# Regrouping the last expert additions of the mixer: token block 0 finishes on the vector engine first, then block 1 on the tensor engine, with gather order, loop lengths and norm order adapted

A Trainium2 kernel in raw Bass, reviewed for correctness before it was run.

## The reference

~~~python
import math
import jax, jax.numpy as jnp
from jax import lax
import numpy as np
D_MODEL = 2048
BATCH = 1
SEQ = 256
DEPTH = 2
CHUNK = 64
N_A = DEPTH // 2
N_B = DEPTH - N_A
CONV_WIDTH = 31
SB_HEADS = 16
SB_HEAD_DIM = D_MODEL // SB_HEADS
Q_BLOCK = 128
PEER_HEADS = 8
N_KEYS = 128
N_EXPERTS = N_KEYS * N_KEYS
PEER_TOPK = 16
D_QUERY = 256
D_QHALF = D_QUERY // 2
TOKEN_BLOCK = 128
ALPHA = (2.0 * DEPTH) ** 0.25
DEEPNORM_BETA = (8.0 * DEPTH) ** -0.25
LN_EPS = 1e-5
kernel_name = "yoco_conformer_stickbreaking_peer"
def layer_norm(x, g, b):
    xf = x.astype(jnp.float32)
    mu = jnp.mean(xf, axis=-1, keepdims=True)
    var = jnp.mean(jnp.square(xf - mu), axis=-1, keepdims=True)
    y = (xf - mu) * lax.rsqrt(var + LN_EPS)
    return (y * g + b).astype(x.dtype)
def conformer_conv(x, w_in, b_in, w_dw, b_dw, ln_g, ln_b, w_out, b_out):
    h = x @ w_in + b_in
    a, gate = jnp.split(h, 2, axis=-1)
    h = a * jax.nn.sigmoid(gate)
    h = lax.conv_general_dilated(
        h, w_dw.astype(h.dtype), window_strides=(1,), padding=[(CONV_WIDTH - 1, 0)],
        dimension_numbers=("NWC", "WIO", "NWC"), feature_group_count=D_MODEL) + b_dw
    h = layer_norm(h, ln_g, ln_b)
    h = jax.nn.swish(h)
    return h @ w_out + b_out
def split_heads(t):
    b, s, _ = t.shape
    return t.reshape(b, s, SB_HEADS, SB_HEAD_DIM).transpose(0, 2, 1, 3)
def stick_breaking_attention(q, k, v):
    seq = q.shape[2]
    scale = SB_HEAD_DIM ** -0.5
    outs = []
    for blk in range(seq // Q_BLOCK):
        t0, t1 = blk * Q_BLOCK, (blk + 1) * Q_BLOCK
        qb = q[:, :, t0:t1]
        kb = k[:, :, :t1]
        vb = v[:, :, :t1]
        z = jnp.einsum("bhtd,bhsd->bhts", qb, kb,
                       preferred_element_type=jnp.float32) * scale
        t_idx = t0 + jnp.arange(Q_BLOCK)[:, None]
        s_idx = jnp.arange(t1)[None, :]
        mask = s_idx < t_idx
        log_one_minus = jnp.where(mask, jax.nn.log_sigmoid(-z), 0.0)
        log_rest = lax.cumsum(log_one_minus, axis=3, reverse=True) - log_one_minus
        att = jnp.where(mask, jnp.exp(jax.nn.log_sigmoid(z) + log_rest), 0.0)
        outs.append(jnp.einsum("bhts,bhsd->bhtd", att.astype(vb.dtype), vb))
    return jnp.concatenate(outs, axis=2)
def peer(x, w_q, sub_keys, u_tab, v_tab):
    b, s, d = x.shape
    n_tok = b * s
    xt = x.reshape(n_tok, d)
    q = (xt @ w_q).reshape(n_tok, PEER_HEADS, 2, D_QHALF)
    sc = jnp.einsum("thcd,hckd->thck", q, sub_keys,
                    preferred_element_type=jnp.float32)
    top_s, top_i = lax.top_k(sc, PEER_TOPK)
    cand_s = (top_s[:, :, 0, :, None] + top_s[:, :, 1, None, :]).reshape(
        n_tok, PEER_HEADS, PEER_TOPK * PEER_TOPK)
    cand_e = (top_i[:, :, 0, :, None] * N_KEYS + top_i[:, :, 1, None, :]).reshape(
        n_tok, PEER_HEADS, PEER_TOPK * PEER_TOPK)
    best_s, best_j = lax.top_k(cand_s, PEER_TOPK)
    experts = jnp.take_along_axis(cand_e, best_j, axis=-1)
    gates = jax.nn.softmax(best_s, axis=-1).astype(x.dtype)
    n_blk = n_tok // TOKEN_BLOCK
    def block_fn(args):
        xb, eb, gb = args
        u = u_tab[eb]
        h = jnp.einsum("thkd,td->thk", u, xb)
        coef = gb * jax.nn.gelu(h, approximate=False)
        return jnp.einsum("thk,thkd->td", coef, v_tab[eb])
    out = lax.map(block_fn, (xt.reshape(n_blk, TOKEN_BLOCK, d),
                             experts.reshape(n_blk, TOKEN_BLOCK, PEER_HEADS, PEER_TOPK),
                             gates.reshape(n_blk, TOKEN_BLOCK, PEER_HEADS, PEER_TOPK)))
    return out.reshape(b, s, d)
def setup_inputs(seed: int = 0) -> dict:
    key = jax.random.key(seed)
    ks = jax.random.split(key, 20)
    D = D_MODEL
    f32 = jnp.float32
    nrm = lambda k, shape, scale: jax.random.normal(k, shape, f32) * scale
    return {
        "x": jax.random.normal(ks[0], (BATCH, SEQ, D), f32),
        "conv_w_in": nrm(ks[1], (N_A, D, 2 * D), D ** -0.5),
        "conv_b_in": nrm(ks[2], (N_A, 2 * D), 0.02),
        "conv_w_dw": nrm(ks[3], (N_A, CONV_WIDTH, 1, D), CONV_WIDTH ** -0.5),
        "conv_b_dw": nrm(ks[4], (N_A, D), 0.02),
        "conv_ln_g": 1.0 + nrm(ks[5], (N_A, D), 0.02),
        "conv_ln_b": nrm(ks[6], (N_A, D), 0.02),
        "conv_w_out": nrm(ks[7], (N_A, D, D), D ** -0.5 * DEEPNORM_BETA),
        "conv_b_out": nrm(ks[8], (N_A, D), 0.02),
        "attn_w_kv": jnp.concatenate([
            nrm(ks[9], (D, D), D ** -0.5),
            nrm(ks[10], (D, D), D ** -0.5 * DEEPNORM_BETA)], axis=1),
        "attn_w_q": nrm(ks[11], (N_B, D, D), D ** -0.5),
        "attn_w_o": nrm(ks[12], (N_B, D, D), D ** -0.5 * DEEPNORM_BETA),
        "peer_w_q": nrm(ks[13], (DEPTH, D, PEER_HEADS * D_QUERY), D ** -0.5),
        "peer_sub_keys": nrm(ks[14], (DEPTH, PEER_HEADS, 2, N_KEYS, D_QHALF), D_QHALF ** -0.5),
        "peer_u": nrm(ks[15], (DEPTH, N_EXPERTS, D), D ** -0.5),
        "peer_v": nrm(ks[16], (DEPTH, N_EXPERTS, D), DEEPNORM_BETA),
        "ln_g": 1.0 + nrm(ks[17], (DEPTH, 2, D), 0.02),
        "ln_b": nrm(ks[18], (DEPTH, 2, D), 0.02),
    }
def reference(x, conv_w_in, conv_b_in, conv_w_dw, conv_b_dw, conv_ln_g, conv_ln_b,
              conv_w_out, conv_b_out, attn_w_kv, attn_w_q, attn_w_o,
              peer_w_q, peer_sub_keys, peer_u, peer_v, ln_g, ln_b):
    k_shared = None
    v_shared = None
    for i in range(DEPTH):
        if i < N_A:
            y = conformer_conv(x, conv_w_in[i], conv_b_in[i], conv_w_dw[i], conv_b_dw[i],
                               conv_ln_g[i], conv_ln_b[i], conv_w_out[i], conv_b_out[i])
        else:
            j = i - N_A
            q = split_heads(x @ attn_w_q[j])
            o = stick_breaking_attention(q, k_shared, v_shared)
            b, _, s, _ = o.shape
            y = o.transpose(0, 2, 1, 3).reshape(b, s, D_MODEL) @ attn_w_o[j]
        x = layer_norm(ALPHA * x + y, ln_g[i, 0], ln_b[i, 0])
        x = layer_norm(ALPHA * x + peer(x, peer_w_q[i], peer_sub_keys[i], peer_u[i], peer_v[i]),
                       ln_g[i, 1], ln_b[i, 1])
        if i == N_A - 1:
            kv = x @ attn_w_kv
            k_part, v_part = jnp.split(kv, 2, axis=-1)
            k_shared = split_heads(k_part)
            v_shared = split_heads(v_part)
    return x
_drawn_inputs = setup_inputs
def setup_inputs(seed=0):
    import zlib
    import numpy as np
    out = dict(_drawn_inputs(seed))
    spreads = {}
    factors = {}
    for name, (base, spread) in spreads.items():
        noise = np.random.default_rng([zlib.crc32(name.encode()), seed]).standard_normal(out[name].shape)
        drawn = base * np.exp(spread * noise) if base else spread * noise
        out[name] = __import__('jax').numpy.asarray(drawn.astype(out[name].dtype))
    for name, factor in factors.items():
        out[name] = (out[name] * factor).astype(out[name].dtype)
    return out
~~~

## The kernel before

This version passed the check below.

Parts that the change does not touch are left out, as marked.

~~~python
from contextlib import ExitStack
import concourse.bass as bass
from concourse import mybir
F32 = mybir.dt.float32
F32R = mybir.dt.float32r
U32 = mybir.dt.uint32
F8 = mybir.dt.float8e4
ALU = mybir.AluOpType
ACT = mybir.ActivationFunctionType
AX_X = mybir.AxisListType.X
P = 128
LN_EPS = 1e-5
TOPK = 16
RING = 4
U_RING = 8
TURNED = (0, 4)
G_RING = 6
D_RING = 4
BATCH = 4
SETS = 4
PAIR = 2
FIRST_ADDS = 32
OPEN_GATHERS = 48
LAST = 6
DOUBLE = 2
EARLY = 8
PLACED = 7
ROOMS = 4
LN_STEPS = 13
LN_HEAD = 9
ROUTING = (("keys", 0, 0, 1), ("pairs", 0, 0, 1), ("keys", 0, 1, 2), ("pairs", 0, 1, 2), ("part", 0, 0, 2),
           ("keys", 1, 0, 2), ("keys", 0, 2, 4), ("pairs", 0, 2, 4), ("keys", 0, 4, 6), ("pairs", 0, 4, 6), ("part", 0, 2, 4),
           ("keys", 0, 6, 8), ("pairs", 0, 6, 8), ("logits", 0, 0, 8), ("part", 0, 4, 8), ("gate", 0, 0, 8),
           ("pairs", 1, 0, 2), ("keys", 1, 2, 4), ("pairs", 1, 2, 4),
           ("keys", 1, 4, 6), ("pairs", 1, 4, 6), ("keys", 1, 6, 8), ("pairs", 1, 6, 8),
           ("part", 1, 0, 4), ("logits", 1, 0, 8), ("part", 1, 4, 8), ("gate", 1, 0, 8))
PART_STEPS = 16
PAIR_ROWS = 4
PAIR_COLS = 4
PAIRS = PAIR_ROWS * TOPK + (TOPK - PAIR_ROWS) * PAIR_COLS
PILOT = 4
CH_GROUPS = ((0, 1), (1, 4), (4, 8), (8, 12), (12, 16))
def build(nc, x, conv_w_in, conv_b_in, conv_w_dw, conv_b_dw, conv_ln_g, conv_ln_b, conv_w_out, conv_b_out,
          attn_w_kv, attn_w_q, attn_w_o, peer_w_q, peer_sub_keys, peer_u, peer_v, ln_g, ln_b, out):
    _, S, D = x.shape
    KC = D // P
    TB = S // P
    W = conv_w_dw.shape[1]
    PAD = W - 1
    HEADS = D // P
    LAYERS, PH, _, NKEY, DQ = peer_sub_keys.shape
    HC = PH * 2
    NEXP = peer_u.shape[1]
    SLOTS = PH * TOPK
    GROUPS = SLOTS // U_RING
    RING_GROUPS = TB * GROUPS - 1
    def act_sets(r):
        return 2 + r % 2
    def act_weighed(layer, r):
        return sum(act_sets(i) for i in range(ROUNDS)) * layer + sum(act_sets(i) for i in range(r))
    def pool_weighed(layer, r):
        return SETS * (ROUNDS * layer + r) - act_weighed(layer, r)
    DOTTED = [s for s in range(U_RING) if s not in TURNED]
    NT, ND = len(TURNED), len(DOTTED)
    HALF = D // 2
    TILES = TB * SLOTS
    ADDS = TILES - LAST // TB
    BATCHES = P // BATCH
    ROUNDS = P // (SETS * PAIR)
    LOOP_ADDS = TILES // G_RING // 2 * 2 * G_RING
    V_COPIES = (LOOP_ADDS - OPEN_GATHERS) // G_RING
    ALPHA = (2.0 * LAYERS) ** 0.25
    SCALE = float(P) ** -0.5
    def route_steps(kind, heads):
        return {"keys": 10 * heads, "pairs": 2 + 5 * heads, "part": PART_STEPS, "logits": 1, "gate": 3}[kind]
    def route_at(kind, tb, first):
        n = ROUTING.index(next(r for r in ROUTING if r[:3] == (kind, tb, first)))
        return sum(route_steps(r[0], r[3] - r[2]) for r in ROUTING[:n])
    def part_done(tb, first):
        return route_at("part", tb, first) + PART_STEPS
    ROUTE_STEPS = sum(route_steps(r[0], r[3] - r[2]) for r in ROUTING)
    Q = D // 512
    PANELS = 8
    assert TB == 2 and KC == 16 and Q == 4 and NKEY == P and DQ == P and HC == KC and EARLY == U_RING
    P_OUT, P_WQ = 2 * PANELS, [3 * PANELS, 8 * PANELS]
    P_K, P_V, P_Q, P_O = 4 * PANELS, 5 * PANELS, 6 * PANELS, 7 * PANELS
    HALVES = 2 * PANELS
    CHUNK_STEPS = W + 2
    def first_half(n):
        return 2 * (n - P_OUT)
    IN_HALVES = 2 * P_OUT
    U_OUT, U_WQ = first_half(P_OUT), [first_half(n) for n in P_WQ]
    U_K, U_V, U_Q, U_O = first_half(P_K), first_half(P_V), first_half(P_Q), first_half(P_O)
    TOKEN_MAJOR = (range(U_OUT, U_OUT + HALVES), range(U_V, U_V + HALVES), range(U_O, U_O + HALVES))
    with ExitStack() as ctx:
        def sb(name, shape, dt=F32):
            return ctx.enter_context(nc.sbuf_tensor(name, shape, dt))
        def sem(name):
            return ctx.enter_context(nc.semaphore(name))
        ps = ctx.enter_context(nc.psum_tensor("ps", [P, 8, 512], F32))
# ... lines 101 to 115 left out
        NB_IN = 2 * KC
# ... lines 117 to 194 left out
        AW = S + P
# ... lines 196 to 259 left out
        v_tab = peer_v.rearrange("l e (c d) -> (l e c) d", c=2)
        def panel_chan(slot):
            return ring[:, slot, :].rearrange("p (c n) -> p c n", c=KC)
        def panel_tok(slot):
            return ring[:, slot, :].rearrange("p (c n) -> p c n", c=2)
        def landed(n):
# ... lines 266 to 290 left out
            return score[:, m // (HC // 2), :, m % (HC // 2) * NKEY:(m % (HC // 2) + 1) * NKEY]
        def ring_group(layer, tb):
            return layer * RING_GROUPS + tb * GROUPS - 1
        def row_at(layer, tb):
            return (ring_group(layer, tb) + 1) * 16
        def turned_banks(h):
            return ps[:, Q + 2 * h:Q + 2 * h + 2, :].rearrange("p a (b c) -> p (a b) c", c=P)
        def add_tile(k):
            if k < 4:
                return work[:, 16384 + k * HALF:16384 + (k + 1) * HALF]
            return more_add[:, k - 4, :]
        def early_banks(n):
            return Q // 2 if n % 2 else 0
        def norm_at(n, tb):
            return (LN_STEPS - early_banks(n)) * tb
        def row_done(n, tb, q):
            return norm_at(n, tb) + LN_HEAD - early_banks(n) + q + 1
        def last_row(k):
            if k < 2:
                return last_v[:, k, :]
            return work[:, (k - 2) * HALF:(k - 1) * HALF]
        def last_weight(j):
            return work[:, 2 * HALF + j * P:2 * HALF + (j + 1) * P]
        def dense_bank(tb, q):
            return Q * tb + q
        def coef_bank(tb):
            return (Q + 2) * tb
        def mix_bank(tb, b):
            return 2 * tb + b
        def adds_by(r):
            return 2 * (r + 1) + (r + 1) % 2
        def divided(k):
            return next(7 + 2 * g for g, (first, last) in enumerate(CH_GROUPS) if first <= k < last)
        def add_sum(tb):
            return ps[:, Q * tb:Q * tb + Q // 2, :].rearrange("p a b -> p (a b)")
        def tap_at(c):
            return (c + 2) * CHUNK_STEPS if c < KC // 2 else (KC // 2 + 2) * CHUNK_STEPS + (c - KC // 2) * (CHUNK_STEPS - 1)
        block = ctx.enter_context(nc.Block())
        @block.sync
        def _(sp):
            for tb in range(TB):
                sp.dma_start(x_tok[:, tb, :], x[0, tb * P:(tb + 1) * P, :]).then_inc(x_loaded[tb], 16)
            def by_columns(w):
# ... lines 334 to 354 left out
            RT = W * KC // 4
# ... lines 356 to 382 left out
            def load_v(layer):
# ... lines 384 to 391 left out
                with sp.Fori(1, full) as i:
                    for k in range(D_RING):
                        sp.wait_ge(d_used, i * D_RING + (layer * NKEY + k + 1))
                        sp.dma_start(all_v[:, k, :], rows[bass.ds(i * (D_RING * P) + k * P, P), HALF:D]).then_inc(v_all[k], 16)
                sp.wait_ge(mix_taken, 2 + BATCHES * TB * (layer + 1))
                for k in range(D_RING):
# ... lines 398 to 403 left out
            load_v(0)
            sp.wait_ge(g_used, G_RING + ADDS - 1)
            for p in range(PANELS):
                load_split(attn_w_kv, P_K + p, p)
# ... lines 408 to 427 left out
        def _(pool):
# ... lines 429 to 453 left out
            for layer in range(LAYERS):
# ... lines 455 to 459 left out
                def issue(tile, half, s, landed_in):
                    pool.indirect_dma_start(
                        tile, None, u_tab, bass.IndirectOffsetOnAxis(ap=index_now[:, half, s:s + 1], axis=0)).then_inc(landed_in, 16)
                def gather_tile(half, s, turns, uses):
                    if s in TURNED:
                        pool.wait_ge(u_turned, turns + (2 * TURNED.index(s) + 2))
                    else:
                        pool.wait_ge(u_used, uses + (DOTTED.index(s) + 1))
                    pool.sem_inc(pool_tick, 1)
                    issue(u_tile(s), half, s, u_row[s])
                def gather_group(tb, group, half, i=None):
# ... lines 471 to 477 left out
                    for s in range(U_RING):
                        gather_tile(half, s, n * (2 * NT) if i is None else i * (4 * NT) + n * (2 * NT),
                                    n * ND if i is None else i * (2 * ND) + n * ND)
                def gather_row(tile, slot, landed_in):
                    pool.indirect_dma_start(
                        tile, None, u_tab, bass.IndirectOffsetOnAxis(ap=index[:, 0, slot:slot + 1], axis=0)).then_inc(landed_in, 16)
                def gather_early(first, last):
                    for e in range(first, last):
# ... lines 486 to 502 left out
                next_half(13)
                gather_early(7, EARLY)
                pool.wait_ge(w_split, U_WQ[layer] + HALVES - 2)
                gather_first(0, 2)
                next_half(HALVES - 1)
                pool.wait_ge(w_split, U_WQ[layer] + HALVES)
                gather_first(2, 4)
                pool.wait_ge(proj, 2 * (P_WQ[layer] + PANELS))
                gather_first(4, U_RING)
                for group in (2, 3):
                    gather_group(0, group, group % 2)
                for tb, first, group, pairs in ((0, 2, 4, 2), (0, 4, 8, 4), (1, 0, 0, 4), (1, 4, 8, 4)):
                    pool.wait_ge(route[layer], part_done(tb, first))
                    with pool.Fori(0, pairs) as i:
                        for half in range(2):
                            gather_group(tb, group + half, half, i)
                per = G_RING // TB
                opened = OPEN_GATHERS // G_RING
                copied = layer * (RING_GROUPS - 1 + V_COPIES) + RING_GROUPS - 1 - opened
                def gather_add(n):
                    pool.wait_ge(g_used, layer * ADDS + n + 1)
                    pool.indirect_dma_start(
                        add_tile(n % G_RING), None, v_tab,
                        bass.IndirectOffsetOnAxis(ap=index_v[:, n % TB, n // TB:n // TB + 1], axis=0)).then_inc(g_row[n % G_RING], 16)
                for n in range(G_RING):
                    if n == 2:
                        pool.wait_ge(h_steps, 2 + 2 * NT * RING_GROUPS * (layer + 1))
                    gather_add(n)
                pool.wait_ge(slot_taken, layer * TB + 2)
                pool.wait_ge(stored_made, (layer + 1) * BATCHES)
                for r in range(ROUNDS):
                    for m in range(act_sets(r), SETS):
                        n = r * SETS + m
                        pool.wait_ge(set_used, layer * ROUNDS * SETS + n + 1)
                        pool.tensor_tensor(out=hot_set[:, m, 0, :, :], in0=hot_8[:, n * PAIR:(n + 1) * PAIR, :],
                                           in1=by_slot[:, 1, 2, n * PAIR:(n + 1) * PAIR].unsqueeze(2).to_broadcast([P, PAIR, P]),
                                           op=ALU.mult).then_inc(set_weighed_pool, 1)
                    for n in range(adds_by(r - 1), adds_by(r)):
                        gather_add(G_RING + n)
                for n in range(G_RING + FIRST_ADDS, OPEN_GATHERS):
                    gather_add(n)
                def gather_adds(half, first_slot, count, copies, n):
                    pool.tensor_copy(index_add[:, half, :, 0:count], index_v[:, :, first_slot]).then_inc(index_copied, 1)
                    pool.wait_ge(index_copied, copies)
                    pool.sem_inc(pool_tick, 1)
                    for k in range(TB * count):
                        pool.wait_ge(g_used, n + k)
                        pool.sem_inc(pool_tick, 1)
                        pool.indirect_dma_start(
                            add_tile(k), None, v_tab,
                            bass.IndirectOffsetOnAxis(ap=index_add[:, half, k % TB, k // TB:k // TB + 1], axis=0)).then_inc(g_row[k], 16)
                with pool.Fori(opened // 2, LOOP_ADDS // (2 * G_RING)) as i:
                    for half in range(2):
# ... lines 556 to 565 left out
        def _(pe):
# ... lines 567 to 605 left out
            def split_chan(u0, taken0, n):
                with pe.Fori(0, HALVES // 8) as i:
                    for j in range(8):
# ... lines 609 to 612 left out
                        else:
                            multiply_chan_by_pass(i, u0, n)
            def split_tok(u0, hi, lo, ready, add, bank_free=None, taken=(), low_last=False):
                def multiply(k, tb):
                    for q in range(Q):
# ... lines 618 to 687 left out
            RT = W * KC // 4
# ... lines 689 to 722 left out
            pe.wait_ge(res_placed, 6)
            split_tok(U_OUT, x_hi, conv_lo, lambda k: pe.wait_ge(conv_split, k + 1), True, None, (), True)
            def peer(layer):
                turn_x(1 + 2 * layer)
# ... lines 727 to 863 left out
                for i in range(ROUNDS):
                    if i % 2 == 0:
                        n = 2 * i
                        pe.wait_ge(open_diag, layer * ROUNDS // 2 + i // 2 + 1)
                        pe.wait_ge(g_row[n % G_RING], (layer * -(-(TILES - n % G_RING) // G_RING) + n // G_RING + 1) * 16)
                        pe.wait_ge(g_used, G_RING + layer * ADDS + n)
                        for q in range(Q // 2):
                            mm = pe.matmul(ps[:, q, :], open_weight[:, i // 2 % 2, :], add_tile(n % G_RING)[:, q * 512:(q + 1) * 512],
# ... lines 872 to 876 left out
                    for q in range(Q // 2, Q):
                        residual(tb, q)
                def weigh(row, tile, tb):
                    for q in range(Q // 2, Q):
                        mm = pe.matmul(ps[:, dense_bank(tb, q), :], mix[tb][:, row, :], tile[:, q * 512 - HALF:(q + 1) * 512 - HALF],
                                       start=False, stop=True, skip_group_check=True)
                    return mm
                full = NKEY // D_RING - 1
                for i in range(full):
                    for k in range(D_RING):
                        pe.wait_ge(v_all[k], (layer * full + i + 1) * 16)
                        weigh(i * D_RING + k, all_v[:, k, :], 0)
                        weigh(i * D_RING + k, all_v[:, k, :], 1).then_inc(d_used, 1)
                for k in range(D_RING):
                    pe.wait_ge(v_last[k], (layer + 1) * 16)
                    mm = weigh(full * D_RING + k, last_row(k), 0)
                mm.then_inc(dense_sum, 1)
                for k in range(D_RING):
                    weigh(full * D_RING + k, last_row(k), 1).then_inc(d_used, 1)
                pe.wait_ge(g_used, G_RING + layer * ADDS + TILES - LAST)
                for j in range(LAST // TB):
                    n = TILES - LAST + TB * j + 1
                    pe.wait_ge(last_diag, layer * (LAST // TB) + j + 1)
                    pe.wait_ge(g_row[n % G_RING], ((layer + 1) * -(-(TILES - n % G_RING) // G_RING)) * 16)
                    for q in range(Q // 2):
                        mm = pe.matmul(ps[:, Q + q, :], last_weight(j), add_tile(n % G_RING)[:, q * 512:(q + 1) * 512],
                                       start=False, stop=True, skip_group_check=True)
                mm.then_inc(last_sum, 1)
            peer(0)
            turn_x(2)
            split_chan(U_K, 16, 2)
            split_tok(U_V, x_hi, x_lo, lambda k: None, False, lambda b: pe.wait_ge(chunk_taken, 8 + 16 + 8 + b + 1))
            def open_o(k, bank):
                pe.wait_ge(w_split, U_O + k + 1)
                tb, q = bank // Q, bank % Q
                for w, xx in passes(k, U_O + k, o_hi, o_lo, None, slice(tb * P, (tb + 1) * P)):
                    pe.matmul(ps[:, bank, :], xx, w[:, q * 512:(q + 1) * 512], start=False, stop=False, skip_group_check=True)
            for t in range(-2, HEADS + 3):
                if t + 2 < HEADS:
                    h = t + 2
                    pe.wait_ge(v_taken, Q + h + 1 if h < 2 else 8)
                    pe.wait_ge(w_split, U_Q + h + 1)
                    if h >= 2:
# ... lines 920 to 975 left out
        def _(act):
# ... lines 977 to 980 left out
            def take_x(n, tb):
                for j in range(Q):
# ... lines 983 to 985 left out
                    act.activation(to[:, 4 * j:4 * j + 4, tb * P:(tb + 1) * P],
                                   ps[:, b, :].rearrange("p (a b) -> p a b", a=4), ACT.Copy).then_inc(xt_taken, 1)
            def norm(n, tb):
                if tb == 0:
                    act.preload_act_table(ACT.Sqrt)
# ... lines 991 to 1062 left out
            def peer(layer):
# ... lines 1064 to 1170 left out
                def open_diagonal(i):
                    if i >= 4:
                        act.wait_ge(g_used, G_RING + layer * ADDS + 2 * (i - 4) + 1)
                    elif layer:
                        act.wait_ge(g_used, G_RING + 2 * (ROUNDS - 4 + i) + 1)
# ... lines 1176 to 1184 left out
                    act.wait_ge(set_used, i * SETS + (layer * ROUNDS * SETS + m + 1))
                    for k in range(PAIR):
                        token = i * (SETS * PAIR) + m * PAIR + k
                        last = act.activation(hot_set[:, m, 0, k, :], hot_8[:, token, :], ACT.Copy,
                                              scale=by_slot[:, 1, 2, token:token + 1])
                    last.then_inc(set_weighed, 1)
                def weigh_round(i, first):
                    weigh_set(i, 0)
                    if not first:
                        take_round(i - 1, 1)
                    weigh_set(i, 1)
                    if act_sets(i) > 2:
                        weigh_set(i, 2)
                    take_round(i, 0)
                for i in range(ROUNDS):
                    if i % 2 == 0 and i >= 4:
                        open_diagonal(i)
                    weigh_round(i, i == 0)
                take_round(ROUNDS - 1, 1)
                act.wait_ge(d_used, D_RING + layer * NKEY + (2 * HALF + LAST // TB * P) // P)
                for j in range(LAST // TB):
                    slot = (TILES - LAST + TB * j + 1) // TB
                    act.activation(last_weight(j), ident[:, :], ACT.Copy, scale=coef[:, 1, slot:slot + 1]).then_inc(last_diag, 1)
                norm(2 * layer + 1, 0)
                if layer == 0:
                    take_x(2, 0)
                    act.wait_ge(d_used, D_RING + NKEY)
                    for u in range(2):
                        round_half(U_K + u)
                norm(2 * layer + 1, 1)
            peer(0)
            take_x(2, 1)
            for u in range(U_K + 2, U_Q + 2):
                round_half(u)
                c = u - 2
                if c < U_V:
                    act.wait_ge(proj, IN_HALVES + c + 1)
                    act.activation(k_t[:, c - U_K, :], ps[:, c % 8, 0:S], ACT.Copy).then_inc(chunk_taken, 1)
                elif c == U_Q - 1:
                    act.wait_ge(first_sum, 2)
                    for b in (0, 1, 2, 3, 6, 7, 4, 5):
                        if b == 6:
                            act.wait_ge(proj, 2 * P_Q)
# ... lines 1228 to 1260 left out
        def _(dve):
# ... lines 1262 to 1268 left out
            for tb in range(TB):
                for c in range(2):
                    cols = slice(c * HALF, (c + 1) * HALF)
                    dve.scalar_tensor_tensor(out=x_tok[:, tb, cols], in0=x_tok[:, tb, cols], scalar=ALPHA,
                                             in1=bias_row[:, cols], op0=ALU.mult, op1=ALU.add).then_inc(x_biased, 1)
            dve.wait_ge(vec_taken, 2)
            taps_by = taps[:, :].rearrange("p (w c) -> p w c", c=KC)
            def column(at):
                return vec[:, bass.ds(at, 1)] if not isinstance(at, int) else vec[:, at:at + 1]
            def gated(i, b, to):
                dve.wait_ge(sig_ready, i * 4 + (b + 1))
                dve.scalar_tensor_tensor(out=to, in0=ps[:, b, 0:S], scalar=column(i * 4 + b),
                                         in1=sig[:, b % 2, :], op0=ALU.add, op1=ALU.mult).then_inc(glu_done, 1)
            def chunk_of(i, b):
                return conv[:, bass.ds(i * 4 + b, 1), :].rearrange("p a b -> p (a b)")
# ... lines 1284 to 1286 left out
            def chunk_taps(i, b, at, with_pilot):
# ... lines 1288 to 1291 left out
                dve.tensor_scalar(acc_c[:, e, 0, :], pad[:, 0:S], tap_c[:, e, 0:1],
                                  column(i * 4 + (NB_IN + b)), ALU.mult, ALU.add).then_inc(conv_steps, 1)
                if with_pilot:
                    dve.scalar_tensor_tensor(out=acc_c[:, e, 1, :], in0=pad[:, 1:1 + S], scalar=tap_c[:, e, 1:2],
# ... lines 1296 to 1298 left out
                for w in range(2, W):
                    dve.wait_ge(conv_steps, at + w)
                    dve.scalar_tensor_tensor(out=acc_c[:, e, w % 2, :], in0=pad[:, w:w + S], scalar=tap_c[:, e, w:w + 1],
                                             in1=acc_c[:, e, w % 2, :], op0=ALU.mult, op1=ALU.add).then_inc(conv_steps, 1)
                dve.wait_ge(conv_steps, at + W + 1)
                return dve.tensor_tensor(out=chunk_of(i, b), in0=acc_c[:, e, 0, :], in1=acc_c[:, e, 1, :], op=ALU.add)
# ... lines 1305 to 1348 left out
            dve.scalar_tensor_tensor(out=ch_rstd[:, 0, :], in0=ps[:, 6, 0:S], scalar=LN_EPS, in1=ch_msq,
                                     op0=ALU.add, op1=ALU.subtract).then_inc(ch_steps, 1)
            def centre(g):
                first, last = CH_GROUPS[g]
# ... lines 1353 to 1388 left out
            for u in range(5, HALVES):
                split_half(U_OUT + u)
                if u + 1 < KC:
                    conv_low(u + 1)
            def norm(n, tb, wait_bank):
                taken = early_banks(n)
                at = norm_at(n, tb) - taken
# ... lines 1396 to 1402 left out
                dve.wait_ge(ln_steps[n], at + 5)
                dve.tensor_scalar(lnv[:, tb, 0:1], mv[:, tb, 1:2], LN_EPS, None, ALU.add).then_inc(ln_steps[n], 1)
                dve.wait_ge(rows_loaded, 32 * (n + 1))
                for c in range(2):
# ... lines 1407 to 1413 left out
                for q in range(Q):
                    cols = slice(q * 512, (q + 1) * 512)
                    dve.scalar_tensor_tensor(out=x_tok[:, tb, cols], in0=ps[:, Q * tb + q, :], scalar=lnv[:, tb, 2:3],
                                             in1=ln_rows[:, 1, cols], op0=ALU.mult, op1=ALU.add).then_inc(ln_steps[n], 1)
            def top16(values, indices, table, rows, at, done):
                for r in range(rows):
# ... lines 1420 to 1437 left out
            def route_pairs(layer, tb, first, last):
# ... lines 1439 to 1443 left out
                for part, rows, cols in ((slice(0, whole), slice(0, PAIR_ROWS), TOPK), (slice(whole, PAIRS), slice(PAIR_ROWS, TOPK), PAIR_COLS)):
                    shape = [P, n, rows.stop - rows.start, cols]
                    dve.tensor_tensor(out=pair_s[:, 0:n, part].rearrange("p t (a b) -> p t a b", b=cols),
                                      in0=keys[:, :, 0, rows].unsqueeze(3).to_broadcast(shape),
                                      in1=keys[:, :, 1, 0:cols].unsqueeze(2).to_broadcast(shape), op=ALU.add).then_inc(done, 1)
                dve.wait_ge(done, at + 2)
                top16(lambda r: best_s[:, tb, first + r, :], lambda r: best_j[:, tb, first + r, :], lambda r: pair_s[:, r, :], n, at + 2, done)
            def part_numbers(layer, tb, first, last):
# ... lines 1452 to 1458 left out
                dve.scalar_tensor_tensor(out=row_f[:, 0, slots], in0=row_j[:, 1, slots], scalar=float(PAIR_ROWS - PAIR_ROWS * TOPK // PAIR_COLS),
                                         in1=row_j[:, 0, slots], op0=ALU.add, op1=ALU.max).then_inc(done, 1)
                dve.tensor_copy(key_f[:, 2 * first:2 * last, :], key_i[:, tb, 2 * first:2 * last, :]).then_inc(done, 1)
                dve.wait_ge(done, at + 4)
# ... lines 1463 to 1465 left out
                dve.scalar_tensor_tensor(out=row_f[:, 1, slots], in0=row_f[:, 0, slots], scalar=float(PAIR_COLS), in1=row_f[:, 1, slots],
                                         op0=ALU.mult, op1=ALU.add).then_inc(done, 1)
                dve.wait_ge(done, at + 6)
                dve.tensor_tensor(out=row_f[:, 1, slots], in0=flat_j, in1=row_f[:, 1, slots], op=ALU.subtract).then_inc(done, 1)
                dve.wait_ge(done, at + 7)
            def part_key(layer, tb, first, last, c):
# ... lines 1472 to 1483 left out
                dve.wait_ge(done, at + 2)
                dve.tensor_reduce(row_e[:, tb, c, slots], hot_s, AX_X, ALU.add).then_inc(done, 1)
                dve.wait_ge(done, at + 3)
            def part_index(layer, tb, first, last):
# ... lines 1488 to 1490 left out
                dve.scalar_tensor_tensor(out=row_f[:, 0, slots], in0=row_e[:, tb, 0, slots], scalar=float(NKEY), in1=row_e[:, tb, 1, slots],
                                         op0=ALU.mult, op1=ALU.add).then_inc(done, 1)
                dve.wait_ge(done, at + 1)
                dve.tensor_scalar(index[:, tb, slots], row_f[:, 0, slots], float(layer * NEXP), None, ALU.add).then_inc(done, 1)
                dve.tensor_scalar(index_v[:, tb, slots], row_f[:, 0, slots], 2.0, float(2 * layer * NEXP), ALU.mult, ALU.add).then_inc(done, 1)
            def gate_logits(layer, tb):
                best = best_s[:, tb, :, :]
                dve.tensor_tensor(out=logits[:, :, :], in0=best, in1=best[:, :, 0:1].to_broadcast([P, PH, TOPK]),
                                  op=ALU.subtract).then_inc(route[layer], 1)
            def gates(layer, tb):
                done = route[layer]
                at = route_at("gate", tb, 0)
                dve.wait_ge(route_exp, TB * layer + tb + 1)
                dve.tensor_reduce(gsum[:, 0, :], logits[:, :, :], AX_X, ALU.add).then_inc(done, 1)
                dve.wait_ge(done, at + 1)
                dve.reciprocal(gsum[:, 1, :], gsum[:, 0, :]).then_inc(done, 1)
# ... lines 1507 to 1516 left out
            def peer(layer):
                def sublayer_sum(tb, q):
# ... lines 1519 to 1522 left out
                    else:
                        dve.wait_ge(proj, 2 * P_WQ[layer])
                def mixer_sum(tb, q):
                    if q == 0 and tb == 0:
                        dve.wait_ge(g_used, G_RING + (layer + 1) * ADDS)
                    elif q == 0:
                        dve.wait_ge(last_sum, layer + 1)
                norm(2 * layer, 0, lambda q: sublayer_sum(0, q))
                norm(2 * layer, 1, lambda q: sublayer_sum(1, q))
                for tb in range(TB):
                    x_low(1 + 2 * layer, tb)
                def dot(tb, tile, landed_in, landed_at, slot):
                    dve.wait_ge(landed_in, landed_at)
                    dve.scalar_tensor_tensor(out=tile, in0=tile, scalar=1.0, in1=x_tok[:, tb, :],
                                             op0=ALU.mult, op1=ALU.mult, accum_out=coef[:, tb, slot]).then_inc(u_used, 1)
                def take_dot(tb, e, steps, slot):
                    dve.wait_ge(h_steps, steps)
                    block = ps[:, 2 + e, 0:P]
                    dve.scalar_tensor_tensor(out=block, in0=block, scalar=1.0, in1=ident[:, :],
                                             op0=ALU.mult, op1=ALU.mult, accum_out=coef[:, tb, slot]).then_inc(h_taken, 1)
                def early_dots(first, last):
                    for e in range(first, last):
# ... lines 1545 to 1583 left out
                def weights(tb):
                    dve.wait_ge(gelu_done, layer * TB + tb + 1)
                    dve.tensor_tensor(out=coef[:, tb, :], in0=coef[:, tb, :], in1=gate[:, tb, :], op=ALU.mult).then_inc(coef_done, 1)
                def add(landed_in, tile, tb, n, slot):
                    dve.wait_ge(landed_in, n[0])
                    dve.wait_ge(g_used, n[1])
                    dve.scalar_tensor_tensor(out=add_sum(tb), in0=tile, scalar=coef[:, tb, slot], in1=add_sum(tb),
                                             op0=ALU.mult, op1=ALU.add).then_inc(g_used, 1)
                def masks(b):
                    if layer or b:
# ... lines 1594 to 1688 left out
                dve.wait_ge(mix_ready, (layer + 1) * BATCHES)
                for e in range(NT):
                    last_dot(1, e)
                weights(1)
                dve.wait_ge(iota_copied, layer + 1)
                mask_round(0)
                uses = [-(-(TILES - k) // G_RING) for k in range(G_RING)]
                def ring_add(n):
                    k = n % G_RING
                    add(g_row[k], add_tile(k), n % TB, ((layer * uses[k] + n // G_RING + 1) * 16, G_RING + layer * ADDS + n - 1),
                        slice(n // TB, n // TB + 1))
                for n in range(ROUNDS):
                    if n:
                        mask_round(n)
                    if n == 0:
                        dve.wait_ge(x_scaled, (layer + 1) * TB)
                    for m in range(adds_by(n - 1), adds_by(n)):
                        if m % 4 == 1:
                            dve.wait_ge(g_used, G_RING + layer * ADDS + m)
                        if m % 4:
                            ring_add(m)
                turns = (TILES - FIRST_ADDS) // G_RING - 1
                with dve.Fori(0, turns) as i:
                    for m in range(G_RING):
                        n = FIRST_ADDS + m
                        k = n % G_RING
                        add(g_row[k], add_tile(k), n % TB,
                            (i * 16 + (layer * uses[k] + n // G_RING + 1) * 16, i * G_RING + (G_RING + layer * ADDS + n - 1)),
                            bass.ds(i * (G_RING // TB) + n // TB, 1))
                for n in range(FIRST_ADDS + turns * G_RING, TILES - LAST):
                    ring_add(n)
                def dense_part(tb):
                    if tb:
                        dve.wait_ge(d_used, D_RING + (layer + 1) * NKEY)
                    else:
                        dve.wait_ge(dense_sum, layer + 1)
                    for q in range(Q // 2, Q):
                        dve.bn_stats(stats[:, tb, q, :], ps[:, Q * tb + q, :]).then_inc(dense_stats, 1)
                dense_part(0)
                dense_part(1)
                for j in range(LAST // TB):
                    n = TILES - LAST + TB * j
                    k = n % G_RING
                    add(g_row[k], add_tile(k), 0, ((layer * uses[k] + n // G_RING + 1) * 16, G_RING + layer * ADDS + TILES - LAST + j),
                        slice(n // TB, n // TB + 1))
                norm(2 * layer + 1, 0, lambda q: mixer_sum(0, q))
                if layer == 0:
                    norm(1, 1, lambda q: mixer_sum(1, q))
                    for tb in range(TB):
                        x_low(2, tb)
                else:
                    norm(2 * layer + 1, 1, lambda q: mixer_sum(1, q))
            peer(0)
            dve.wait_ge(w_split, U_K + 2)
            for u in range(U_K + 2, U_Q + 2):
                split_half(u)
            for t in range(-1, HEADS + 3):
                if t + 3 < HEADS + 2:
                    split_half(U_Q + t + 3)
                if 0 <= t - 2 < HEADS:
                    h = t - 2
                    dve.wait_ge(rest_ready, h + 1)
                    dve.tensor_tensor(out=att[:, h % 5, :], in0=att[:, h % 5, :], in1=ps[:, 2 + h % 2, 0:AW],
                                      op=ALU.subtract).then_inc(z_logit, 1)
                if 0 <= t < HEADS:
                    h = t
                    z = att[:, h % 5, :]
# ... lines 1756 to 1760 left out
                if 0 <= t - 1 < HEADS:
# ... lines 1762 to 1764 left out
                    dve.scalar_tensor_tensor(out=s, in0=att[:, h % 5, :], scalar=0.0, in1=s,
                                             op0=ALU.max, op1=ALU.add).then_inc(z_soft, 1)
                    dve.wait_ge(z_soft, 2 * h + 1)
                    diagonal = s.rearrange("p (a b) -> p a b", b=P)[:, 0:3:2, :]
# ... lines 1769 to 1785 left out
_INS = ["x", "conv_w_in", "conv_b_in", "conv_w_dw", "conv_b_dw", "conv_ln_g", "conv_ln_b", "conv_w_out", "conv_b_out",
        "attn_w_kv", "attn_w_q", "attn_w_o", "peer_w_q", "peer_sub_keys", "peer_u", "peer_v", "ln_g", "ln_b"]
def kernel(**inputs):
# ... lines 1789 to 1793 left out
    for name in _INS:
        a = np.ascontiguousarray(inputs[name])
        arrays[f"in_{name}"] = a
        args.append(nc.dram_tensor(f"in_{name}", a.shape, mybir.dt.from_np(a.dtype), kind="ExternalInput").ap())
    out = nc.dram_tensor("out_dram", inputs["x"].shape, F32, kind="ExternalOutput").ap()
# ... lines 1799 to 1802 left out
~~~

## The change

The last twelve expert rows of each layer are reordered so that six rows of token block 0 come first and six rows of token block 1 follow. The vector engine finishes block 0 and starts its layer norm, while the tensor engine adds the six block 1 rows through diagonal weights. A helper `add_of` maps a ring position to its token block and slot for the gathers, weights and adds. The statistics of block 1's dense half move behind block 0's norm, so that norm starts earlier.

~~~diff
--- before.py
+++ after.py
@@ -20,9 +20,9 @@
 SETS = 4
 PAIR = 2
 FIRST_ADDS = 32
 OPEN_GATHERS = 48
-LAST = 6
+LAST = 12
 DOUBLE = 2
 EARLY = 8
 PLACED = 7
 ROOMS = 4
@@ -66,9 +66,9 @@
     TILES = TB * SLOTS
     ADDS = TILES - LAST // TB
     BATCHES = P // BATCH
     ROUNDS = P // (SETS * PAIR)
-    LOOP_ADDS = TILES // G_RING // 2 * 2 * G_RING
+    LOOP_ADDS = (TILES - LAST) // (2 * G_RING) * 2 * G_RING
     V_COPIES = (LOOP_ADDS - OPEN_GATHERS) // G_RING
     ALPHA = (2.0 * LAYERS) ** 0.25
     SCALE = float(P) ** -0.5
     def route_steps(kind, heads):
@@ -308,8 +308,13 @@
         def last_row(k):
             if k < 2:
                 return last_v[:, k, :]
             return work[:, (k - 2) * HALF:(k - 1) * HALF]
+        def add_of(n):
+            last = TILES - LAST
+            if n < last:
+                return n % TB, n // TB
+            return (n - last) // (LAST // TB), last // TB + (n - last) % (LAST // TB)
         def last_weight(j):
             return work[:, 2 * HALF + j * P:2 * HALF + (j + 1) * P]
         def dense_bank(tb, q):
             return Q * tb + q
@@ -520,11 +525,12 @@
                 opened = OPEN_GATHERS // G_RING
                 copied = layer * (RING_GROUPS - 1 + V_COPIES) + RING_GROUPS - 1 - opened
                 def gather_add(n):
                     pool.wait_ge(g_used, layer * ADDS + n + 1)
+                    tb, slot = add_of(n)
                     pool.indirect_dma_start(
                         add_tile(n % G_RING), None, v_tab,
-                        bass.IndirectOffsetOnAxis(ap=index_v[:, n % TB, n // TB:n // TB + 1], axis=0)).then_inc(g_row[n % G_RING], 16)
+                        bass.IndirectOffsetOnAxis(ap=index_v[:, tb, slot:slot + 1], axis=0)).then_inc(g_row[n % G_RING], 16)
                 for n in range(G_RING):
                     if n == 2:
                         pool.wait_ge(h_steps, 2 + 2 * NT * RING_GROUPS * (layer + 1))
                     gather_add(n)
@@ -894,9 +900,9 @@
                 for k in range(D_RING):
                     weigh(full * D_RING + k, last_row(k), 1).then_inc(d_used, 1)
                 pe.wait_ge(g_used, G_RING + layer * ADDS + TILES - LAST)
                 for j in range(LAST // TB):
-                    n = TILES - LAST + TB * j + 1
+                    n = TILES - LAST // TB + j
                     pe.wait_ge(last_diag, layer * (LAST // TB) + j + 1)
                     pe.wait_ge(g_row[n % G_RING], ((layer + 1) * -(-(TILES - n % G_RING) // G_RING)) * 16)
                     for q in range(Q // 2):
                         mm = pe.matmul(ps[:, Q + q, :], last_weight(j), add_tile(n % G_RING)[:, q * 512:(q + 1) * 512],
@@ -1202,9 +1208,9 @@
                     weigh_round(i, i == 0)
                 take_round(ROUNDS - 1, 1)
                 act.wait_ge(d_used, D_RING + layer * NKEY + (2 * HALF + LAST // TB * P) // P)
                 for j in range(LAST // TB):
-                    slot = (TILES - LAST + TB * j + 1) // TB
+                    _, slot = add_of(TILES - LAST // TB + j)
                     act.activation(last_weight(j), ident[:, :], ACT.Copy, scale=coef[:, 1, slot:slot + 1]).then_inc(last_diag, 1)
                 norm(2 * layer + 1, 0)
                 if layer == 0:
                     take_x(2, 0)
@@ -1706,9 +1712,9 @@
                         if m % 4 == 1:
                             dve.wait_ge(g_used, G_RING + layer * ADDS + m)
                         if m % 4:
                             ring_add(m)
-                turns = (TILES - FIRST_ADDS) // G_RING - 1
+                turns = (TILES - LAST - FIRST_ADDS) // G_RING
                 with dve.Fori(0, turns) as i:
                     for m in range(G_RING):
                         n = FIRST_ADDS + m
                         k = n % G_RING
@@ -1723,16 +1729,18 @@
                     else:
                         dve.wait_ge(dense_sum, layer + 1)
                     for q in range(Q // 2, Q):
                         dve.bn_stats(stats[:, tb, q, :], ps[:, Q * tb + q, :]).then_inc(dense_stats, 1)
-                dense_part(0)
+                for j in range(LAST // TB):
+                    n = TILES - LAST + j
+                    k = n % G_RING
+                    tb, slot = add_of(n)
+                    if j == LAST // TB - 2:
+                        dense_part(0)
+                    add(g_row[k], add_tile(k), tb, ((layer * uses[k] + n // G_RING + 1) * 16, G_RING + layer * ADDS + n - 1),
+                        slice(slot, slot + 1))
+                norm(2 * layer + 1, 0, lambda q: mixer_sum(0, q))
                 dense_part(1)
-                for j in range(LAST // TB):
-                    n = TILES - LAST + TB * j
-                    k = n % G_RING
-                    add(g_row[k], add_tile(k), 0, ((layer * uses[k] + n // G_RING + 1) * 16, G_RING + layer * ADDS + TILES - LAST + j),
-                        slice(n // TB, n // TB + 1))
-                norm(2 * layer + 1, 0, lambda q: mixer_sum(0, q))
                 if layer == 0:
                     norm(1, 1, lambda q: mixer_sum(1, q))
                     for tb in range(TB):
                         x_low(2, tb)
~~~

## The check

The check is the build for the chip, then a run in the instruction-level simulator with its race detector on. The run must end, and the outputs must be finite and agree with the reference within bounds. The ways it can end:

A. it passes
B. a data race: two accesses to the same memory (SBUF, PSUM or DRAM) that nothing orders, a PSUM bank conflict among them
C. a semaphore race: a wait that different increments can meet, or an increment or clear that is not ordered with a wait and can change what the wait sees
D. deadlock or hang: instructions wait on each other for ever, whether the build finds the cycle, the simulator stops, or the run times out
E. NaN or inf turns up in an output or on the way
F. wrong values: finite, but they differ from the reference by more than the check allows
G. a read of memory that was never written or still holds another tile's data, or an access out of bounds
H. the build refuses the kernel: no space, an operand or instruction that the hardware rules do not allow, or a check of the builder such as low-precision accumulation
I. the chip stops the program with an error

## The review, before the run

Constants: TB = 2, SLOTS = 128, TILES = 256, G_RING = 6. LAST is now 12, so ADDS = 250, LOOP_ADDS = 240 and V_COPIES = 32.

**Tile mapping, safe.** `add_of` gives `n % 2, n // 2` below 244. It gives (0, 122..127) for 244..249 and (1, 122..127) for 250..255. Every slot of both blocks appears once. ACT, PE, DVE and `gather_add` agree on it.

**Loop lengths, safe.** The pool loop runs trips 4..19 of 12 tiles, so 48..239, which is 32 copies and matches V_COPIES. The hidden tail presumably runs 240..255 through `gather_add`. On DVE, `turns` = 212 // 6 = 35 covers 32..241, and `ring_add` then does 242 and 243. Nothing in the alternating loop reaches the regrouped tail.

**`g_row` counts, safe.** Tile 244 is use 41 of slot 4, and tile 250 is use 42, which is the slot's last. PE waits for 42 uses on slots 4 and 5 and 43 on slots 0..3, which are tiles 250..255.

**Ring reuse, safe.** `gather_add(250)` overwrites tile 244 after `g_used >= layer*ADDS + 251`, meaning adds 0..244 are done. Gather 255 needs all 250 adds, and exactly 250 are made.

**Diagonal weights, safe as far as shown.** Six weights occupy `work` columns 2048..2815. The ACT wait on `d_used` grows to 22 rows of 128, which covers them.

**PE against DVE in PSUM, safe.** PE adds into banks 4 and 5 after `g_used >= G_RING + layer*ADDS + 244`, so add 243, the last DVE add to block 1, is done. The DVE tail works in banks 0 and 1.

**Accumulator order on DVE, not closed.** `add` reads and writes `add_sum(tb)`, and the order between two neighbouring `add` calls comes from `dve.wait_ge(g_used, n[1])`. In `ring_add` the target is `G_RING + layer*ADDS + n - 1`, which proves adds 0..n-2. That suffices while blocks alternate, because n-2 is the previous add to the same accumulator.

The tail now holds six consecutive adds with tb = 0 and keeps that target:
- Add 244 waits for base + 243. The previous block 0 add, 242, is proven done.
- Add 245 waits for base + 244, which adds 0..243 satisfy. Add 244 may still be writing banks 0 and 1.
- Adds 246..249 have the same gap.

The old tail waited for `TILES - LAST + j`, which covered every earlier add.

Nothing else supplies the edge. Gather 245 needs only `g_used >= layer*ADDS + 246`, which is adds 0..239, so its landing says nothing about add 244. `dense_part(0)`, placed before j = 4, waits on `dense_sum` and not on `g_used`.

Program order is not enough. The Trainium skill's VectorE page says the pipeline drain does not make a same-engine read after write safe, and that a semaphore does. The kernel follows that rule elsewhere: `dve.wait_ge(done, at + 1)` before `dve.reciprocal`, and `conv_steps` waits between taps. The race detector should report an unordered write and read of banks 0 and 1 in layer 0.

**Order of the norm.** `norm(2*layer+1, 0)` now precedes `dense_part(1)`. If its hidden wait on `dense_stats` counts both blocks, DVE would hang there. A per-block count is fine, and the race comes earlier in any case. `mixer_sum(0, 0)` waits for all 250 adds, so only the adds among themselves lack order.

**KV load.** `sp.wait_ge(g_used, G_RING + ADDS - 1)` used to imply that both dense parts had been passed. It now implies only `dense_sum`, so PE may still be weighing the last rows for block 1. Whether the panels overlap those operands is not shown. This is a second possible race.

**Numerics.** Each accumulator keeps its slot order; only the engine that adds block 1's slots 122..124 changes, from the vector engine to the tensor engine. No new dtype or shape appears.

The least trusted place is `G_RING + layer * ADDS + n - 1` in the tail's `add` call.

Chances: A 6%, B 84%, C 1%, D 5%, E 0.5%, F 2%, G 1%, H 0.4%, I 0.1%.

Forecast: B

## The result

The version failed with a data race.

~~~text
RaceCondition: Single-core race (core 0)
READ(ps) without proper synchronization with prior op WRITE(ps) which is DVE instruction #1606, but this READ is only synchronized with DVE instructions through #1605.
Prior Instruction I-16685 : DVE TensorScalarPtr wait:S[g_used]>=249 out=[dt.float32@ps_set:[[4096, 128], [1, 1024]]] in=[dt.float32@more_add_64_set:[[2048, 128], [1, 1024]], dt.float32@coef_set+122:[[256, 128], [1, 1]], dt.float32@ps_set:[[4096, 128], [1, 1024]]] op0=AluOpType.mult reverse0=False op1=AluOpType.add reverse1=False apply_transpose=False is_tensor_scalar_addr=False is_scalar_tensor_tensor=True is_tensor_tensor_scan=False negate_second_output=False  update:S[g_used]++1
Current Instruction I-16688 : DVE TensorScalarPtr wait:S[g_used]>=250 out=[dt.float32@ps_set:[[4096, 128], [1, 1024]]] in=[dt.float32@more_add_64_set+1024:[[2048, 128], [1, 1024]], dt.float32@coef_set+123:[[256, 128], [1, 1]], dt.float32@ps_set:[[4096, 128], [1, 1024]]] op0=AluOpType.mult reverse0=False op1=AluOpType.add reverse1=False apply_transpose=False is_tensor_scalar_addr=False is_scalar_tensor_tensor=True is_tensor_tensor_scan=False negate_second_output=False  update:S[g_used]++1
~~~

## The repair

A later version passed the same check. Against the failing version:

~~~diff
--- before.py
+++ after.py
@@ -1730,19 +1730,19 @@
                         dve.wait_ge(dense_sum, layer + 1)
                     for q in range(Q // 2, Q):
                         dve.bn_stats(stats[:, tb, q, :], ps[:, Q * tb + q, :]).then_inc(dense_stats, 1)
                 for j in range(LAST // TB):
                     n = TILES - LAST + j
                     k = n % G_RING
                     tb, slot = add_of(n)
                     if j == LAST // TB - 2:
                         dense_part(0)
-                    add(g_row[k], add_tile(k), tb, ((layer * uses[k] + n // G_RING + 1) * 16, G_RING + layer * ADDS + n - 1),
+                    add(g_row[k], add_tile(k), tb, ((layer * uses[k] + n // G_RING + 1) * 16, G_RING + layer * ADDS + n),
                         slice(slot, slot + 1))
                 norm(2 * layer + 1, 0, lambda q: mixer_sum(0, q))
                 dense_part(1)
                 if layer == 0:
                     norm(1, 1, lambda q: mixer_sum(1, q))
                     for tb in range(TB):
                         x_low(2, tb)
                 else:
                     norm(2 * layer + 1, 1, lambda q: mixer_sum(1, q))
~~~

## Why

**The fault.** Each call of `add` reads `add_sum(tb)` in PSUM, adds a scaled row and writes the sum back to the same place. The order between two such calls comes from `dve.wait_ge(g_used, n[1])`. The tail passes `G_RING + layer * ADDS + n - 1` as that target.

After the changed code has finished adds 0..m-1 of layer 0, `g_used` stands at 6 + m. So the target for add n proves only adds 0..n-2. That is enough while the blocks alternate, as in `ring_add`, where add n-1 belongs to the other accumulator and n-2 is the last one on the same banks.

`add_of` ends the alternation. Tiles 244..249 all map to token block 0, slots 122..127, so add n-1 now writes the accumulator that add n reads.

**The message, counted out.** For layer 0:
- j = 0 gives n = 244, slot 122, ring tile 4 and target 6 + 243 = 249. This is the prior instruction, with `wait:S[g_used]>=249`, `coef_set+122` and `more_add_64_set` at offset 0.
- j = 1 gives n = 245, slot 123, ring tile 5 and target 250. This is the current instruction, with `wait:S[g_used]>=250`, `coef_set+123` and `more_add_64_set+1024`.

Adds 0..243 alone bring the semaphore to 250, so add 245 may go without add 244. Both instructions read and write `ps` at offset 0, 1024 columns, which is banks 0 and 1. The tool states the same: the write is DVE instruction #1606, and the read is synchronized only through #1605. The first instance, between j = 0 and j = 1, stops the run.

The wait on `g_row` does not help. By the wait in `gather_add`, whose call for the tail is among the lines left out, gather 245 asks for `g_used` of at least 246, which is adds 0..239.

**The version before.** Its tail also added only block 0, but with target `G_RING + layer * ADDS + TILES - LAST + j`. Its DVE adds were numbered in that order, so the target proved every earlier add.

**The repair.** The one changed line raises the target to `G_RING + layer * ADDS + n`. In the tail n is `TILES - LAST + j`, so this is the old expression again. Add 245 now waits for 251, which add 244 alone can supply. The last add, 249, waits for 255, which adds 0..248 supply, so the tail does not wait for itself. Layer 1 shifts all of this by ADDS = 250.

This is a cure: each add now waits for completion of the one whose result it reads. It does not hide the access from the checker.

**What has nothing to do with it.** The repair keeps `add_of`, the new `LOOP_ADDS` and `turns`, the tile choice on PE and ACT, and `norm` before `dense_part(1)`. That version passed, so none of these is a fault under this check. The same holds for the unchanged KV wait `g_used, G_RING + ADDS - 1`.

**Not settled.** The run stopped at the first pair. Adds 246..249 carry the same short target by arithmetic, but no report for them is shown. Between adds 247 and 248 stand the `bn_stats` calls of `dense_part(0)`; whether the checker would have reported that pair is not run.

## On a chip

The Trainium skill's VectorE page says that program order and the pipeline drain do not make a same-engine read after write safe, and that stale reads were measured on trn2 without a semaphore. Those measurements are of a one-column operand and of a tile's tail, not of a 1024-column PSUM accumulation through the same access pattern. So the failing version relies on an order that nothing guarantees, but whether sums would really come out wrong is not shown.

## The review in hindsight

The review named the fault, the pair and the letter. The deciding step was to ask what the target in `add` proves: it worked out that `n - 1` covers adds 0..n-2, and then asked which add last touched the same accumulator. "That suffices while blocks alternate" is the sentence that separates the sound use in `ring_add` from the unsound one in the tail. It also compared with the old target, `TILES - LAST + j`, which is the value the repair brings back.

It closed the other ways the order could have arisen: the gather's own wait, and `dense_part(0)` waiting on `dense_sum`.

Its two side doubts, `norm` before `dense_part(1)` and the KV load's wait, stayed as they were in the version that passed, so neither is a fault under this check. Both depended on lines left out, and the review marked them as open.

## What to carry to other kernels

When a change reorders work among several accumulators, recompute for every wait which earlier operation it proves complete, and compare that with the last operation on the same accumulator. A target one short still covers the previous add to the same accumulator while two accumulators alternate, and misses it once two neighbours share one. Program order alone does not make a VectorE read of an earlier VectorE write safe: look for a semaphore wait or an explicit drain between the two. When a loop is rewritten with a new index, translate the old wait target into that index and see whether the value is kept.
